# A change to a kernel

A Trainium2 kernel in raw Bass. Each change is traced through the code before it is run; then its result is given, and at the end why.

## The inputs

From the reference program:

~~~python
D_MODEL = 1024
BATCH = 1
SEQ = 256
DEPTH = 2
GRID_W = 64
CTX_LEN = 256
CONV_CH = 256
CONV_WIDTH = 31
NAT_HEADS = 4
NAT_HEAD_DIM = 64
NAT_W = NAT_HEADS * NAT_HEAD_DIM
NAT_KH = 8
NAT_KW = 16
FNET_GROUPS = 4
FNET_GROUP_DIM = 64
FNET_W = FNET_GROUPS * FNET_GROUP_DIM
GQA_Q_HEADS = 8
GQA_KV_HEADS = 2
GQA_HEAD_DIM = 64
GQA_Q_W = GQA_Q_HEADS * GQA_HEAD_DIM
GQA_KV_W = GQA_KV_HEADS * GQA_HEAD_DIM
GQA_WINDOW = 128
GQA_BLOCK = 128
ROPE_BASE = 10000.0
PEER_HEADS = 8
PEER_N_KEYS = 128
PEER_N_EXPERTS = PEER_N_KEYS * PEER_N_KEYS
PEER_TOPK = 16
PEER_D_KEY = 256
PEER_CHUNK = 128
N_BRANCH = 4
LN_EPS = 1e-5
NEG_INF = -1e30
DEEPNORM_ALPHA = (2 * DEPTH) ** 0.25
DEEPNORM_BETA = (8 * DEPTH) ** -0.25
IN_SIZES = (2 * CONV_CH, NAT_W, NAT_W, NAT_W, FNET_W, GQA_Q_W, GQA_KV_W, GQA_KV_W, N_BRANCH * D_MODEL)
IN_TOTAL = sum(IN_SIZES)
kernel_name = "hybrid_parallel_branch_peer_diffusion_block"
_drawn_inputs = setup_inputs
def setup_inputs(seed: int = 0) -> dict:
    key = jax.random.key(seed)
    ks = jax.random.split(key, 28)
    f32 = jnp.float32
    D = D_MODEL
    L = DEPTH
    def nrm(k, shape, s):
        return jax.random.normal(k, shape, f32) * s
    return {
        "x": nrm(ks[0], (BATCH, SEQ, D), 1.0),
        "c": nrm(ks[1], (BATCH, D), 1.0),
        "ctx": nrm(ks[2], (BATCH, CTX_LEN, D), 1.0),
        "c_ctx": nrm(ks[3], (D,), 1.0),
        "w_ada": nrm(ks[4], (L, D, 6 * D), D ** -0.5),
        "b_ada": nrm(ks[5], (L, 6 * D), 0.01),
        "w_in": nrm(ks[6], (L, D, IN_TOTAL), D ** -0.5),
        "b_in": nrm(ks[7], (L, IN_TOTAL), 0.01),
        "conv_w": nrm(ks[8], (L, CONV_WIDTH, CONV_CH), CONV_WIDTH ** -0.5),
        "conv_b": nrm(ks[9], (L, CONV_CH), 0.01),
        "conv_ln_g": 1.0 + nrm(ks[10], (L, CONV_CH), 0.1),
        "conv_ln_b": nrm(ks[11], (L, CONV_CH), 0.01),
        "nat_rpb": nrm(ks[12], (L, NAT_HEADS, 2 * NAT_KH - 1, 2 * NAT_KW - 1), 0.1),
        "gqa_sink": nrm(ks[13], (L, GQA_Q_HEADS), 1.0),
        "w_branch_a": nrm(ks[14], (L, CONV_CH, D), CONV_CH ** -0.5),
        "w_branch_b": nrm(ks[15], (L, NAT_W, D), NAT_W ** -0.5),
        "w_branch_c": nrm(ks[16], (L, FNET_W, D), FNET_W ** -0.5),
        "w_branch_d": nrm(ks[17], (L, GQA_Q_W, D), GQA_Q_W ** -0.5),
        "w_out": nrm(ks[18], (L, D, D), D ** -0.5 * DEEPNORM_BETA),
        "ln1_g": 1.0 + nrm(ks[19], (L, D), 0.1),
        "ln1_b": nrm(ks[20], (L, D), 0.01),
        "peer_wq": nrm(ks[21], (L, D, PEER_HEADS * PEER_D_KEY), D ** -0.5),
        "peer_k1": nrm(ks[22], (L, PEER_HEADS, PEER_N_KEYS, PEER_D_KEY // 2), (PEER_D_KEY // 2) ** -0.5),
        "peer_k2": nrm(ks[23], (L, PEER_HEADS, PEER_N_KEYS, PEER_D_KEY // 2), (PEER_D_KEY // 2) ** -0.5),
        "peer_u": nrm(ks[24], (L, PEER_N_EXPERTS, D), D ** -0.5),
        "peer_v": nrm(ks[25], (L, PEER_N_EXPERTS, D), DEEPNORM_BETA),
        "ln2_g": 1.0 + nrm(ks[26], (L, D), 0.1),
        "ln2_b": nrm(ks[27], (L, D), 0.01),
    }
def setup_inputs(seed=0):
    import zlib
    import numpy as np
    out = dict(_drawn_inputs(seed))
    spreads = {}
    factors = {'b_in': 4.754,
     'conv_b': 16.24,
     'conv_ln_b': 22.208,
     'nat_rpb': 5.342,
     'gqa_sink': 8.0,
     'ln2_b': 2.857}
    for name, (base, spread) in spreads.items():
        noise = np.random.default_rng([zlib.crc32(name.encode()), seed]).standard_normal(out[name].shape)
        drawn = base * np.exp(spread * noise) if base else spread * noise
        out[name] = __import__('jax').numpy.asarray(drawn.astype(out[name].dtype))
    for name, factor in factors.items():
        out[name] = (out[name] * factor).astype(out[name].dtype)
    return out
~~~

## The kernel

This version passes the check below. Parts that the changes do not touch are left out, as marked.

~~~python
import concourse.bass as bass
from concourse import mybir
from contextlib import ExitStack
F32 = mybir.dt.float32
BF16 = mybir.dt.bfloat16
U32 = mybir.dt.uint32
ALU = mybir.AluOpType
ACT = mybir.ActivationFunctionType
AX = mybir.AxisListType.X
D = 1024
P = 128
TOK = 256
TT = TOK // P
KD = D // P
DEPTH = 2
GRID_W = 64
ROWS = TOK // GRID_W
TAPS = 31
DH = 64
NAT_H, GQA_H = 4, 8
RPB_W = 31
NAT_DR = 15
NB = 4
KEPT = 3
HEADS, TOPK, NKEY = 8, 16, 128
SEG = 2 * HEADS
PAIR_B, PAIR_C = TOPK, TOPK + 7 * 8
PAIRS = PAIR_C + 8
LN_EPS = 1e-5
ALPHA = (2 * DEPTH) ** 0.25
SCALE = DH ** -0.5
LOWEST = -3.0e38
# ... lines 33 to 45 stand in the diff
SLOT = GATE_B
WAVE = TT * 2 * TOK + 2 * P + P + 2 * TOK
ADA = 8
ROW_TILES = [(0, i) for i in range(ADA, 24)] + [(1, i) for i in range(24)]
ROW_SLOTS, ROW_AT = 6, 2
LAT0, CTX0, LAT1 = 0, 1, 2
class Front:
    def __init__(self, layer, stream, units, own, tiles=tuple(range(TT)), weights=None):
        self.l, self.s, self.units, self.own, self.tiles, self.weights = layer, stream, units, own, tiles, weights
        self.t0, self.nt = tiles[0], len(tiles)
        self.cols = slice(self.t0 * P, (self.t0 + self.nt) * P)
class Back:
    def __init__(self, layer, stream, f, front, early, apart):
        self.l, self.s, self.f, self.front, self.early, self.apart = layer, stream, f, front, early, apart
UNITS_CV = [("T", 0, 0, ("cv", 0)), ("T", 0, 1, ("cv", 1)), ("T", 1, 0, ("cv", 2)), ("T", 1, 1, ("cv", 3))]
UNITS_Q = [("T", 2, 0, ("nq", 0)), ("T", 2, 1, ("nq", 1))]
UNITS_K = [("T", 3, 0, ("nk", 0)), ("T", 3, 1, ("nk", 1))]
UNITS_V = [("N", 4, 0, 0), ("N", 4, 0, 1)]
UNITS_F = [("N", 5, 1, 0), ("N", 5, 1, 1)]
UNITS_GQ = [("Q", 6, 0, ("gq", 0)), ("Q", 6, 1, ("gq", 1)), ("Q", 7, 0, ("gq", 2)), ("Q", 7, 1, ("gq", 3))]
UNITS_GKV = [("T", 8, 0, ("gk", 0)), ("V", 8, 1, 0), ("V", 8, 1, 1)]
ALL_UNITS = UNITS_CV + UNITS_Q + UNITS_K + UNITS_V + UNITS_F + UNITS_GQ + UNITS_GKV
KV_UNITS = UNITS_K + UNITS_V + UNITS_GKV
REST_UNITS = UNITS_CV + UNITS_Q + UNITS_F + UNITS_GQ
KV0 = Front(0, 1, KV_UNITS, False)
FL0 = Front(0, 0, ALL_UNITS, True)
FC0 = Front(0, 1, REST_UNITS, True)
FL1 = Front(1, 0, ALL_UNITS, True)
KV1A = Front(1, 1, UNITS_K + UNITS_V[0:1] + UNITS_GKV[0:2], False, (0,))
KV1B = Front(1, 1, UNITS_K + UNITS_V[1:2] + [UNITS_GKV[0], UNITS_GKV[2]], False, (1,), KV1A)
BL0 = Back(0, 0, LAT0, FL0, False, True)
BC0 = Back(0, 1, CTX0, FC0, False, False)
BL1 = Back(1, 0, LAT1, FL1, True, True)
OF = {LAT0: BL0, CTX0: BC0, LAT1: BL1}
BESIDE = {FC0: BL0, FL1: BC0}
VECTOR_TAPS = (FL0, FC0, FL1,)
ORDER = [LAT0, CTX0, LAT1]
SLACK = 2 * GRP
SCRIPT = [("ada", 0, 0, 4), ("norm", KV0), ("ada", 0, 4, 8), ("norm", FL0), ("front", KV0), ("front", FL0),
          ("back", BL0),
          ("norm", FC0), ("front", FC0), ("back", BC0),
          ("after", 0, 0, SLACK), ("residual", LAT0, 0), ("after", 0, 1, SLACK), ("residual", LAT0, 1),
          ("norm", FL1), ("front", FL1), ("early", BL1),
          ("after", 1, 0, SLACK), ("residual", CTX0, 0), ("norm", KV1A), ("front", KV1A), ("part", BL1),
          ("after", 1, 1, 0), ("residual", CTX0, 1),
          ("norm", KV1B), ("front", KV1B), ("back", BL1),
          ("after", 2, 0, SLACK), ("residual", LAT1, 0), ("after", 2, 1, 0), ("residual", LAT1, 1)]
SHARE = {"ada": 1.0, "ln": 1.5, "unit": 0.9, "fft": 0.9, "rope": 1.2, "job": 2.0, "conv": 1.3, "gate": 1.1, "out": 0.9,
         "sum": 1.5, "rows": 2.5, "wq": 0.95, "sel": 2.5, "res": 2.0,
         "late": 2.4, "cut": 0.8, "part": 1.2}
TILE_READY = "tile ready"
LATE = 8
BEHIND = 4
X_BANKS = {("front", "unit"): (0, 1, 4, 5), ("front", "sel"): (0, 1, 4, 5),
           ("back", "out"): (0, 1, 4, 5)}
class Weave:
    def __init__(self):
        self.seen, self.ready, self.done, self.limit = [], 0, 0, TT * P
        self.stage, self.stages = None, []
    def token(self, experts):
        self.stages.append(self.stage)
        next(experts)
        self.done += 1
    def run(self, parts, experts, tile_ready=None):
        credit = 0.0
        for what, *args in SCRIPT:
            if what == "after":
                turn, tile, slack = args
                while self.done < turn * TOK + (tile + 1) * P + slack:
                    assert self.done < min(self.ready, self.limit)
                    self.token(experts)
                continue
            for step in parts[what](*args):
                self.seen.append(step)
                self.stage = (what, step)
                if step == TILE_READY:
                    self.ready += P
                    if tile_ready:
                        tile_ready()
                    continue
                room = min(self.ready, self.limit)
                credit = credit + SHARE[step] if self.done < room else 0.0
                while credit >= 1.0 and self.done < room:
                    self.token(experts)
                    credit -= 1.0
            if what == "residual":
                self.limit += P
            self.stage = None
class Chain:
    def __init__(self, eng, sem):
        self.eng, self.sem, self.n = eng, sem, 0
    def add(self, ins):
        self.n += 1
        ins.then_inc(self.sem, 1)
# ... lines 140 to 170 left out
def front_counts(r):
    act = sum(u[0] in "TQ" for u in r.units)
    n = dict(xnT=r.nt, u_ready=r.nt, unit=len(r.units), unit_act=act, unit_dve=len(r.units) - act)
    if r.own:
        n["unit"] += 6
# ... lines 176 to 180 left out
def build(nc, x, ctx, ccols, cols_c, w_ada, w_rows, w_in, w_gate, w_out, w_q, w_key, b_in, nat_bias, gqa_sink, peer_uv0, peer_uv1,
          ident_c, wave_c, band_c, iota_c, strip_c, out):
    es = ExitStack()
    with es:
# ... lines 185 to 188 left out
        def part(of, at, shape, dt=F32):
# ... lines 190 to 197 left out
            elif len(shape) == 3:
                v = v.rearrange("p (a b c) -> p a b c", a=shape[0], b=shape[1])
            return v
        ring = sb("ring", [P, SLOTS, 2 * D])
        silu_c = part(ring[:, 1, :], 0, [KD, 32])
# ... lines 203 to 205 left out
        W = sb("W", [P, NW, SLOT])
# ... lines 207 to 301 left out
        junk = ring[:, SLOTS - 2, :].rearrange("p (h d) -> p h d", h=2)
        crow = ring[:, SLOTS - 1, :].rearrange("p (s d) -> p s d", s=2)
# ... lines 304 to 323 left out
        w_land = [sem(f"weights_landed{k}") for k in range(NW)]
# ... lines 325 to 340 left out
        class At:
            def __init__(self, base):
                self.base = base
            def __getitem__(self, n):
                return stage[n]
            def at(self, n, v):
                return v + self.base.get(n, 0)
        at_of = {}
        reached = {}
        for what, *args in SCRIPT:
# ... lines 351 to 357 left out
            if what == "front":
                adds = front_counts(key)
            elif what == "back":
# ... lines 361 to 365 left out
        expert_land = [sem(f"expert_rows_landed{k}") for k in range(SLOTS)]
        dotted = sem("half_rows_dotted")
        summed = sem("halves_summed")
        weighed = sem("groups_weighed")
        xr_land = [sem("x_rows_landed0"), sem("x_rows_landed1")]
        xb_s = sem("x_broadcast")
        gelu_s = sem("gelu_done")
        w_s = sem("expert_weights_ready")
        y_out = sem("sums_copied")
        out_s = sem("out_written")
        kept_s = [sem("even_gates_kept"), sem("odd_gates_kept")]
        block = es.enter_context(nc.Block())
        woven = {}
        def token(g, k):
            return g // NR * P + k * NR + g % NR
        def slot_of(q, n):
            whole = q * TOK + n
            return whole % SLOTS, 16 * (whole // SLOTS + 1)
        def mod_count(l, part_):
            return (1, 2)[part_] if l == 0 else 3
        def row_banks(f, tt):
            return (4, 4, 4) if f == LAT1 and tt == 0 else (2, 4, 2)
        def y_of(f, tt):
            return ysb[:, :] if tt == 0 else scratch[:, 1, :] if f == CTX0 else y_second
        def s_of(s, n, e):
            return bank((6 if s == 0 and n % 2 else 2) + e)
        def exp_of(s, n):
            if s:
                return part(scr, n % 3 * 2 * TOK, [2, TOK])
            return part(scr, n % 3 * D, [2, 2 * TOK]) if n % 3 < 2 else part(ysb, 0, [2, 2 * TOK])
        def late_exps(g):
            return part(mix, 14 * TOK, [8, P]) if g == 2 else part(scr, g * D, [8, P])
        def first_part(n):
            br, c, qt = JOBS[n]
            return yb[:, (2, 6)[br] + c, qt * P:(qt + 1) * P]
        def group_out(g):
            at = (2, 6, 8)[g]
            return yb[:, at:at + 2, :].rearrange("p c t -> p (c t)")
        def x_plan(stages):
            banks, used = [], {}
            for n in range(len(ORDER) * TOK):
                own = X_BANKS.get(stages[n], (0, 1)) if n < 2 * TOK else (2, 3) if n >= 2 * TOK + P and n % 2 else (0, 1)
                for h in range(2):
                    b = min(own, key=lambda k: used.get(k, -1)) if len(own) > 2 else own[h]
                    used[b] = len(banks)
                    banks.append(b)
            return banks
        def x_ahead(stages, n):
            return len(X_BANKS.get(stages[n], (0, 1))) - 2 if n + 1 < 2 * TOK and stages[n] == stages[n + 1] else 0
        def gate_order(b):
            return BY_SWEEP if b is BC0 else BY_TILE
        def gate_turn(b, n):
            return n + (b is BC0 and n >= AMID)
        def gate_bank(b, n, c0, c1):
            return bank(2 + gate_turn(b, n) % 4, c0, c1)
        conv_bank = 2 + AMID % 4
        def unit_bank(n, c1=TOK):
            return bank(2 + n % 2, 0, c1)
        def out_bank(m):
            return bank(m % (4 if m < KD else 2), 0, P)
        def query_pass(b):
            return 16 * (apart_turn(b) + 1)
# ... lines 428 to 434 stand in the diff
        def _(sp):
            read_by, rows_asked = [], [0]
            def wtile(reader, value, *srcs):
                n = len(read_by)
                if n >= NW:
                    sp.wait_ge(*read_by[n - NW])
                read_by.append((reader, value))
                at = 0
                for src in srcs:
                    width = src.shape[-1]
                    sp.dma_start(W[:, n % NW, at:at + width], src).then_inc(w_land[n % NW], 16)
                    at += width
                return n % NW
            def rtile():
                n = rows_asked[0]
                if n == len(ROW_TILES):
                    return
                rows_asked[0] += 1
                if n >= ROW_SLOTS:
                    sp.wait_ge(row_done, n - ROW_SLOTS + 1)
                sp.dma_start(ring[:, ROW_AT + n % ROW_SLOTS, :], w_rows[n]).then_inc(row_land[n % ROW_SLOTS], 16)
            def layer_rows(l):
                sp.dma_start(brow[:, 0:4 * P], b_in[l, C_NV * P:C_GQ * P].partition_broadcast(P)).then_inc(lrow_s, 16)
                sp.dma_start(brow[:, 4 * P:5 * P],
                             b_in[l, C_GV * P:C_GATE * P].partition_broadcast(P)).then_inc(lrow_s, 16)
                sp.dma_start(sink[:, :], gqa_sink[l].partition_broadcast(P)).then_inc(lrow_s, 16)
            def ada(l, lo, hi):
                for i in range(lo, hi):
                    wtile(ada_p, i + 1, w_ada[i])
                    if l == 0 and i == 2:
                        sp.dma_start(X[:, 1], ctx[0].rearrange("(t p) d -> p t d", p=P)).then_inc(x_land[1], 16)
                    if l == 0 and i == 7:
                        layer_rows(0)
                        sp.dma_start(X[:, 0], x[0].rearrange("(t p) d -> p t d", p=P)).then_inc(x_land[0], 16)
                        for dst, src in [(band[:, :, :], band_c), (iota[:, :], iota_c)]:
                            sp.dma_start(dst, src).then_inc(consts, 16)
                        sp.dma_start(bias[:, :, :, :], nat_bias[0]).then_inc(bias_s, 16)
            def norm(r):
                pass
            def front(r):
                a = at_of["front", r]
                if r is FL1:
                    sp.wait_ge(a["unit_dve"], a.at("unit_dve", 0))
                    layer_rows(1)
                if r.weights:
                    return
                last = a if r is not KV1A else at_of["front", KV1B]
                for n, u in enumerate(r.units):
                    if n + 1 == len(r.units) or r.units[n + 1][1] != u[1]:
                        wtile(a["unit"], last.at("unit", n + 1), w_in[r.l, u[1]])
                        if r in (KV0, FL0):
                            rtile()
                if r.own:
                    wave_slot[r] = len(read_by) % NW
                    if r.s == 0:
                        wtile(a["roped"], a.at("roped", 1), wave_c)
                    else:
                        wtile(a["unit"], a.at("unit", len(r.units) + 6), wave_c)
            def query_weights(b):
                if b is BL0:
                    sp.wait_ge(row_done, len(ROW_TILES))
                else:
                    sp.wait_ge(weighed, ORDER.index(b.f) * NG)
                for t in range(QUERY_SLOTS):
                    sp.dma_start(ring[:, query_slot(b, t), :], w_q[b.l, t]).then_inc(query_land[t], 16)
            def back(b):
                a, l = at_of["back", b], b.l
                if b.early:
                    for k in range(2):
                        sp.wait_ge(kept_s[k], 8 * KD)
                    query_weights(b)
                if b.early:
                    for j in range(KD):
                        merge_slot[j] = wtile(a["merged"], a.at("merged", 2 * j + 2), kept_gates[j],
                                              w_gate[l, j, :, TILE + 2 * P:GATE_A],
                                              w_gate[l, j, :, GATE_A + TILE + 2 * P:GATE_A + GATE_B])
                if not b.early:
                    for n, (j, g) in enumerate(gate_order(b)):
                        if n % 2 == 0:
                            tile_of = w_gate[l, j, :, GATE_A:GATE_A + GATE_B] if g else w_gate[l, j, :, 0:GATE_A]
                            wtile(a["gate"], a.at("gate", n + 2), tile_of)
                            if b is BL0:
                                for _ in range(1 if not g else 3 if j == 0 else 2):
                                    rtile()
                for t in range(4 * TT if b.apart else 4):
                    wtile(a["wo"], a.at("wo", 2 * t + 2), w_out[l, t % 4])
                    if b is BL0:
                        rtile()
                assert rows_asked[0] == len(ROW_TILES)
                if b.apart:
                    wtile(a["sc_ps"], a.at("sc_ps", 16), w_key[l])
                    if not b.early:
                        query_weights(b)
                    return
                for t in range(8):
                    wtile(a["wo"], a.at("wo", KD + 2 * t + 2), w_q[l, t])
                    if t == 2:
                        sp.wait_ge(a["xnT"], a.at("xnT", TT))
                        sp.dma_start(scr, w_key[l]).then_inc(a["kT_land"], 16)
            def early(b):
                a, before = at_of["early", b], at_of["back", BC0]
                sp.wait_ge(before["sel_s"], before.at("sel_s", 2 * TT))
                sp.dma_start(bias[:, :, :, :], nat_bias[1]).then_inc(bias_s, 16)
                for j in range(KD):
                    wtile(a["gate"], a.at("gate", 4 * j + 2), w_gate[b.l, j, :, 0:TILE + 2 * P])
                    wtile(a["gate"], a.at("gate", 4 * j + 4), w_gate[b.l, j, :, GATE_A:GATE_A + TILE + 2 * P])
            def part_(b):
                pass
            def residual(f, tt):
                if f == LAT1:
                    a = at_of["residual", f]
                    sp.wait_ge(a["x_new"], a.at("x_new", tt + 1))
                    sp.dma_start(out[0, tt * P:(tt + 1) * P], X[:, 0, tt, :]).then_inc(out_s, 16)
            for dst, src in [(cc[:, :, :], ccols), (ident[:, :], ident_c), (cols[:, :, :], cols_c), (strips[:, :], strip_c)]:
                sp.dma_start(dst, src).then_inc(first, 16)
            parts = dict(ada=ada, norm=norm, front=front, early=early, part=part_, back=back, residual=residual)
# ... lines 551 to 555 left out
        def _(pool):
# ... lines 557 to 568 left out
            def norm(r):
                for tt in r.tiles:
                    yield "ln"
            def front(r):
                for tt in r.tiles:
                    yield "ln"
                for n in range(len(r.units)):
                    for half in range(2):
                        yield "unit"
# ... lines 578 to 580 left out
                if r.own:
# ... lines 582 to 640 left out
            def ask(n):
# ... lines 642 to 650 left out
                if whole >= SLOTS:
                    pool.wait_ge(weighed, (whole - SLOTS) // GRP + 1)
                t = token(n // GRP, n % GRP)
                slot, _ = slot_of(q, n)
                if b.apart and SLOTS - QUERY_SLOTS <= n < SLOTS:
                    pool.wait_ge(a["wo"], a.at("wo", TT * KD + 16 + 2 * (n - SLOTS + QUERY_SLOTS) + 2))
                pool.indirect_dma_start(ring[:, slot, :], None, (peer_uv0, peer_uv1)[b.l],
                                        bass.IndirectOffsetOnAxis(eT[:, f % 2, t:t + 1], 0)).then_inc(expert_land[slot], 16)
            def ask_ahead():
                while asked[0] < min(weave.done + 1 + LEAD, weave.ready):
                    ask(asked[0])
                    asked[0] += 1
            def experts():
                while True:
                    ask_ahead()
                    yield
            weave.run(dict(ada=ada, norm=norm, front=front, early=early, part=part_, back=back, residual=residual), experts(), ask_ahead)
        @block.tensor
        def _(pe):
            T = nc.tensor
            tiles, landed = [0], [0] * NW
            def arrived(transfers=1):
                n = tiles[0]
                tiles[0] += 1
                landed[n % NW] += 16 * transfers
                pe.wait_ge(w_land[n % NW], landed[n % NW])
                return n % NW
            def ada_product(l, i, pb):
                s_ = arrived()
                if i >= 2:
                    pe.wait_ge(ada_c, i - 1)
                for k in range(KD):
                    last = T.matmul(PS[32 * (k % 4):32 * (k % 4) + 32, pb * 512:pb * 512 + 2 * P], silu_c[:, k, :],
                                    W[:, s_, k * 2 * P:(k + 1) * 2 * P], start=(k < 4), stop=(k >= 4))
                last.then_inc(ada_p, 1)
            def ada_turn(l, i, cb):
                pe.wait_ge(ada_c, i + 1)
                for c in range(2):
                    last = T.matmul(bank(cb, 4 * i + 2 * c, 4 * i + 2 * c + 2), stage_c[:, i % 2, c * P:(c + 1) * P],
                                    strips[:, :], start=True, stop=True)
                last.then_inc(ada_t, 1)
            def ada(l, lo, hi):
                for i in range(lo, hi):
                    ada_product(l, i, 2 + i % 2)
                    if i > lo:
                        ada_turn(l, i - 1, 4)
                    if i == hi - 1:
                        ada_turn(l, i, 4)
                    yield "ada"
            def norm(r):
                for tt in r.tiles:
                    yield "ln"
            def transposes(a, normed, tiles=tuple(range(TT)), at=(2, 4)):
                for n, tt in enumerate(tiles):
                    pe.wait_ge(normed["xn"], normed.at("xn", n + 1))
                    for k in range(KD):
                        last = T.transpose(bank(at[tt] + k // 4, (k % 4) * P, (k % 4 + 1) * P),
                                           scratch[:, tt, k * P:(k + 1) * P], ident[:, :])
                    last.then_inc(a["xnT"], 1)
                    yield "ln"
            def row(at, col):
                for k in range(KD):
                    last = T.matmul(bank(at + k // 4, (k % 4) * P, (k % 4 + 1) * P),
                                    col[:, k:k + 1].to_broadcast([P, P]), ident[:, :], start=True, stop=True)
                return last
            def norm_rows_made(l, at):
                for q in range(2):
                    row(at[q], cols[:, l, R_L1 + q * KD:R_L1 + (q + 1) * KD]).then_inc(lnrow_p, 1)
            front_slots = {}
            def front(r):
                a = at_of["front", r]
                u_ = uK if r is KV0 else uT
                if r is KV0:
                    pe.wait_ge(mod_s, 1)
                if r is KV1B:
                    norm_rows_made(1, (2, 6))
                if r is FL0:
                    for tt in r.tiles:
                        yield "ln"
                else:
                    yield from transposes(a, at_of["norm", r], r.tiles)
                pe.wait_ge(a["u_ready"], a.at("u_ready", r.nt))
                kinds = [u[0] in "TQ" for u in r.units]
                slot = None
                def evacuated(m):
                    if kinds[m]:
                        pe.wait_ge(a["unit_act"], a.at("unit_act", sum(kinds[:m + 1])))
                    else:
                        pe.wait_ge(a["unit_dve"], a.at("unit_dve", m + 1 - sum(kinds[:m + 1])))
                for n, (kind, tile, blk, dst) in enumerate(r.units):
                    if r.weights:
                        slot = front_slots[tile]
                    elif not n or r.units[n - 1][1] != tile:
                        slot = front_slots[tile] = arrived()
                    if n >= 2:
                        evacuated(n - 2)
                    for k in range(KD):
                        wk = W[:, slot, k * 2 * P:(k + 1) * 2 * P]
                        go = dict(start=(k == 0), stop=(k == KD - 1))
                        if kind in "TQ":
                            last = T.matmul(unit_bank(n, r.nt * P), wk[:, blk * P:(blk + 1) * P], u_[:, k, r.cols], **go)
                        elif kind == "N":
                            last = T.matmul(unit_bank(n), u_[:, k, dst * P:(dst + 1) * P], wk, **go)
                        else:
                            last = T.matmul(unit_bank(n, P), u_[:, k, dst * P:(dst + 1) * P], wk[:, P:2 * P], **go)
                        if k == KD // 2 - 1:
                            yield "unit"
                    last.then_inc(a["unit"], 1)
                    if r is KV0 and n == 0:
                        for _ in transposes(at_of["front", FL0], at_of["norm", FL0], FL0.tiles, (6, 0)):
                            pass
                    yield "unit"
                na, nu = sum(kinds), len(r.units)
                pe.wait_ge(a["unit_dve"], a.at("unit_dve", nu - na))
                pe.wait_ge(a["unit_act"], a.at("unit_act", na))
                if r in BESIDE:
                    b = at_of["back", BESIDE[r]]
                    pe.wait_ge(b["sel"], b.at("sel", TT))
                    T.transpose(bank(3, 0, P), isel_s[:, 0, :], ident[:, :])
                    T.transpose(bank(3, P, 2 * P), ts[:, :, :].rearrange("p h k -> p (h k)"), ident[:, :])\
                        .then_inc(b["selT"], 1)
                    pe.wait_ge(b["sel_s"], b.at("sel_s", 2 * TT))
                    yield "sel"
                    yield TILE_READY
                if not r.own:
                    return
                assert arrived() == wave_slot[r]
                x_back(4, 5)
                dft, dftg, rot, _ = waves(r)
                for q in range(4):
                    cs, ct = q // 2, q % 2
                    for tt in range(TT):
                        last = T.matmul(bank(2 + q, 0, TOK), nvf[r.s][:, tt, 2 * P + ct * P:2 * P + (ct + 1) * P],
                                        dft[:, tt, cs, :], start=(tt == 0), stop=(tt == TT - 1))
                    last.then_inc(a["unit"], 1)
                    if q % 2:
                        yield "fft"
                pe.wait_ge(a["unit_act"], a.at("unit_act", na + 4))
                for ct in range(2):
                    for cs in range(2):
                        last = T.matmul(bank(2 + ct, 0, TOK), dftg[:, cs, :], fs[:, cs, ct, :],
                                        start=(cs == 0), stop=(cs == 1))
                    last.then_inc(a["unit"], 1)
                yield "fft"
                pe.wait_ge(a["unit_act"], a.at("unit_act", na + 6))
                if r.s == 0:
                    for q in range(5):
                        last = T.matmul(PS[:, 2 * 512 + q * TOK:2 * 512 + (q + 1) * TOK], rot, gqk[:, q, :],
                                        start=True, stop=True)
                    last.then_inc(a["ropemm"], 1)
                    if r is FL0:
                        conv_mean(at_of["back", BL0], 1)
                    yield "rope"
                    if r is FL0:
                        conv_variance(at_of["back", BL0], 1)
                    pe.wait_ge(a["roped"], a.at("roped", 1))
                    yield "rope"
# ... lines 808 to 822 left out
            def gate_half(b, slot, n, k0=0, k1=KD):
                wg = W[:, slot, 0:TILE].rearrange("p (k b n) -> p k b n", k=KD, b=2)
                for k in range(k0, k1):
                    T.matmul(gate_bank(b, n, 0, TOK), wg[:, k, n % 2, :], uT[:, k, :], start=(k == 0), stop=(k == KD - 1))
            def gates(b, a, slot):
                for n, (j, g) in enumerate(gate_order(b)):
                    if n and n % 2 == 0:
                        slot = arrived()
# ... lines 831 to 837 left out
                    elif gate_turn(b, n) >= 4:
                        before = gate_turn(b, n) - 4
                        pe.wait_ge(a["merged"], a.at("merged", before + (before < AMID or b is not BC0)))
                    if n >= 2:
                        gate_half(b, slot, n, 0, KD // 2)
                    yield "gate"
                    if n >= 2:
                        gate_half(b, slot, n, KD // 2, KD)
# ... lines 846 to 850 left out
                    for k in range(YB_TILES[g]):
                        last = T.matmul(gate_bank(b, n, TOK, 2 * TOK), W[:, slot, w0 + k * P:w0 + (k + 1) * P],
# ... lines 853 to 855 left out
            def early(b):
# ... lines 857 to 859 left out
                for n in range(4 * KD):
                    g = n % 4
                    if g % 2 == 0:
                        slot = arrived()
# ... lines 864 to 867 left out
                    wg = W[:, slot, 0:TILE].rearrange("p (k b n) -> p k b n", k=KD, b=2)
# ... lines 869 to 873 left out
                    if g % 2 == 0:
                        for k in range(2):
                            last = T.matmul(bank(2 + n % 4, TOK, 2 * TOK), W[:, slot, TILE + k * P:TILE + (k + 1) * P],
# ... lines 877 to 881 left out
            def merge(a):
                for j in range(KD):
                    slot = arrived(3)
                    for m, (at, kt) in enumerate(((2, 2), (6, 4))):
# ... lines 886 to 888 left out
                        for k in range(kt):
                            w0 = KEPT * TOK + (2 * m + k) * P
                            last = T.matmul(bank(2 + n % 4, TOK, 2 * TOK), W[:, slot, w0:w0 + P], yb[:, at + k, :],
# ... lines 892 to 898 left out
            def apart(b, a):
                l = b.l
                base = TT * KD
                slot = None
                for m in range(base):
                    tt, n = m // KD, m % KD
                    if n % 2 == 0:
                        slot = arrived()
                    if m >= 4 and m != KD:
                        pe.wait_ge(a["wo_s"], a.at("wo_s", m - (3 if m < KD else 1)))
                    for k in range(KD):
                        last = T.matmul(out_bank(m), W[:, slot, k * 2 * P + n % 2 * P:k * 2 * P + (n % 2 + 1) * P],
# ... lines 911 to 922 left out
                keys = part(W[:, arrived(), :], 0, [SEG, NKEY])
                def unit(tt, u):
# ... lines 925 to 929 left out
                    for k in range(KD):
                        w0 = k * 2 * P + u % 2 * P
                        last = T.matmul(bank(2 + u % 2, 0, P), ring[:, query_slot(b, u // 2), w0:w0 + P], uT[:, k, tt * P:(tt + 1) * P],
# ... lines 933 to 954 left out
                for u in range(16):
                    unit(0, u)
# ... lines 957 to 966 left out
                for u in range(16 - BEHIND):
                    unit(1, u)
# ... lines 969 to 980 left out
                for q in range(LATE):
                    u = 16 - BEHIND + q
                    if u < 16:
                        unit(1, u)
# ... lines 985 to 1006 left out
            def back(b):
# ... lines 1008 to 1057 left out
                for n in range(0 if b.early else len(JOBS) + 3):
# ... lines 1059 to 1063 left out
                    if not b.early and 0 <= ahead < 2:
                        if not ahead:
                            begun.append(arrived())
# ... lines 1067 to 1083 left out
                slot = None
                for n in range(KD):
                    if n % 2 == 0:
                        slot = arrived()
                    if n >= 2:
                        pe.wait_ge(a["wo_s"], a.at("wo_s", n - 1))
                    for k in range(KD):
                        last = T.matmul(unit_bank(n), W[:, slot, k * 2 * P + n % 2 * P:k * 2 * P + (n % 2 + 1) * P],
# ... lines 1092 to 1118 left out
                for u in range(21):
                    if u < 16:
                        if u % 2 == 0:
                            slot = arrived()
# ... lines 1123 to 1126 left out
                        for k in range(KD):
                            last = T.matmul(bank(2 + u % 2, 0, TOK),
                                            W[:, slot, k * 2 * P + u % 2 * P:k * 2 * P + (u % 2 + 1) * P], uT[:, k, :],
# ... lines 1130 to 1161 left out
            def part_(b):
                a = at_of["part", b]
                x_back(4, 5)
                for n, (br, c, qt) in enumerate(JOBS):
# ... lines 1166 to 1168 left out
                    for e, r_ in enumerate(halves()):
                        q_ = of_q[r_, c, qt * P:(qt + 1) * P]
                        own, ctx_ = (nkb_l[r_, c, :], nkb_c[r_, c, 0:P]) if br == 0 else (gqk[r_, 4, :], gkc[r_, 0:P])
                        T.matmul(bank(2 + e, 0, TOK), q_, own, start=True, stop=True)
# ... lines 1173 to 1269 left out
            def experts():
                for q, f in enumerate(ORDER):
                    b = OF[f]
                    a = at_of["back", b]
                    def weigh(g):
# ... lines 1275 to 1278 left out
                        for h in range(2):
                            for k in range(GRP):
                                slot, _ = slot_of(q, g * GRP + k)
                                last = T.matmul(PS[k * NR:(k + 1) * NR, (6 + h) * 512:(7 + h) * 512],
                                                zcol[:, g % 2, k, NR - 1 - at:2 * NR - 1 - at],
                                                ring[:, slot, D + h * 512:D + (h + 1) * 512],
# ... lines 1285 to 1310 left out
            woven["pe"].run(dict(ada=ada, norm=norm, front=front, early=early, part=part_, back=back, residual=residual), experts())
        @block.scalar
        def _(act):
# ... lines 1314 to 1334 left out
            def norm(r):
                for tt in r.tiles:
# ... lines 1337 to 1339 left out
            def spread(a, n, tiles, t0=0):
                act.wait_ge(a["stat"], a.at("stat", n + 1))
                A(sd[:, t0:t0 + tiles], mv[:, t0:t0 + tiles, 1:2].rearrange("p t a -> p (t a)"), ACT.Sqrt, bias=eps[:, 0:1])\
                    .then_inc(a["std"], 1)
            def modulate(a, l, s, u_, shift, scale, tiles=tuple(range(TT))):
# ... lines 1345 to 1347 left out
                for n, tt in enumerate(tiles):
# ... lines 1349 to 1356 left out
            def front(r):
                a, l, s = at_of["front", r], r.l, r.s
                if r is KV1B:
                    act.wait_ge(weighed, 2 * NG)
                    norm_rows_kept(1, (2, 6))
                if r is FL0:
                    for tt in r.tiles:
                        yield "ln"
                else:
                    yield from modulate(a, l, s, uK if r is KV0 else uT, 0, 8, r.tiles)
# ... lines 1367 to 1371 left out
                for n, (kind, tile, blk, dst) in enumerate(r.units):
                    yield "unit"
                    if kind in "TQ":
                        col = R_GQ + dst[1] if kind == "Q" else 2 * tile + blk
                        act.wait_ge(a["unit"], a.at("unit", n + 1))
# ... lines 1377 to 1384 left out
                    if r is KV0 and 1 <= n < 5:
                        f_ = at_of["front", FL0]
# ... lines 1387 to 1392 left out
                    yield "unit"
# ... lines 1394 to 1397 left out
                if not r.own:
                    return
                nu = len(r.units)
                for q in range(4):
                    act.wait_ge(a["unit"], a.at("unit", nu + q + 1))
# ... lines 1403 to 1405 left out
                for q in range(2):
                    act.wait_ge(a["unit"], a.at("unit", nu + 4 + q + 1))
# ... lines 1408 to 1469 left out
            def apart(b, a):
# ... lines 1471 to 1478 left out
                def unit(tt, u):
# ... lines 1480 to 1510 left out
                for u in range(16):
# ... lines 1512 to 1515 left out
                    unit(0, u)
# ... lines 1517 to 1524 left out
                for u in range(16 - BEHIND):
                    unit(1, u)
# ... lines 1527 to 1544 left out
                for q in range(LATE):
                    u = 16 - BEHIND + q
                    if u < 16:
                        unit(1, u)
# ... lines 1549 to 1575 left out
            def back(b):
# ... lines 1577 to 1601 left out
                f_ = at_of["front", b.front]
# ... lines 1603 to 1656 left out
            def part_(b):
                a, f_ = at_of["part", b], at_of["front", b.front]
# ... lines 1659 to 1726 left out
            def experts():
                for q, f in enumerate(ORDER):
                    behind = {LAT0: CTX0}.get(f)
                    for n in range(TOK):
                        g, k = n // GRP, n % GRP
                        if k == GRP - 1:
# ... lines 1733 to 1736 left out
                            elif behind is not None:
# ... lines 1738 to 1750 left out
            woven["act"].run(dict(ada=ada, norm=norm, front=front, early=early, part=part_, back=back, residual=residual), experts())
        @block.vector
        def _(dve):
# ... lines 1754 to 1766 left out
            def spread(a, n, tiles, t0=0):
                dve.wait_ge(a["std"], a.at("std", n + 1))
                ch.link(V.reciprocal(sd[:, t0:t0 + tiles], sd[:, t0:t0 + tiles]))
            def normalised(dst, src, t):
                return V.tensor_scalar(dst, src, mv[:, t, 0:1], sd[:, t:t + 1], ALU.subtract, ALU.mult)
            def normed_rows(a, s, turn, tiles=tuple(range(TT))):
                stats([X[:, s, tt, :] for tt in tiles], a["stat"], tiles[0])
                spread(a, turn, len(tiles), tiles[0])
                for tt in tiles:
                    before = a.at("xnT", tt + 1 if a is at_of["norm", FL0] else tt + 1 - TT if len(tiles) == TT else 0)
# ... lines 1777 to 1789 left out
            def row_products():
                dve.wait_ge(crow_s, 2)
                for n, (l, i) in enumerate(ROW_TILES):
                    slot = n % ROW_SLOTS
                    dve.wait_ge(row_land[slot], 16 * (n // ROW_SLOTS + 1))
                    if n:
                        dve.wait_ge(row_done, n)
                    for c in range(2):
                        for s_ in range(2):
                            w_ = ring[:, ROW_AT + slot, c * D:(c + 1) * D]
# ... lines 1800 to 1813 left out
            def convolve(r):
                a = at_of["front", r]
                b = [b for b in OF.values() if b.front is r][0]
# ... lines 1817 to 1840 left out
            def norm(r):
                if r in (KV0, FL0):
                    dve.wait_ge(x_land[r.s], 16)
                if r is KV1A:
                    for k in range(2):
                        dve.wait_ge(kept_s[k], 8 * KD)
                yield from normed_rows(at_of["norm", r], r.s, 0, r.tiles)
            def front(r):
                a, l, s = at_of["front", r], r.l, r.s
                for tt in r.tiles:
# ... lines 1851 to 1859 left out
                def taken(n):
                    kind, tile, blk, dst = r.units[n]
                    if kind == "N":
                        dve.wait_ge(a["unit"], a.at("unit", n + 1))
                        V.tensor_tensor(nvf[s][:, dst, blk * 2 * P:(blk + 1) * 2 * P], unit_bank(n),
                                        brow[:, blk * 2 * P:(blk + 1) * 2 * P], ALU.add).then_inc(a["unit_dve"], 1)
                    elif kind == "V":
                        dve.wait_ge(a["unit"], a.at("unit", n + 1))
# ... lines 1868 to 1871 left out
                for n in range(len(r.units)):
# ... lines 1873 to 1880 left out
                    yield "unit"
# ... lines 1882 to 1885 left out
                    yield "unit"
                taken(len(r.units) - 1)
# ... lines 1888 to 1893 left out
                if not r.own:
# ... lines 1895 to 1947 left out
            def gates(b, a, beside):
# ... lines 1949 to 1963 left out
                for n in range(NB * KD):
                    if n:
                        merged(n - 1)
                    if b is BC0 and n == AMID + 1:
                        for _ in taps[b.front]:
# ... lines 1969 to 1981 left out
            def early(b):
                a = at_of["early", b]
                for _ in taps.get(b.front, ()):
# ... lines 1985 to 2020 left out
            def back(b):
# ... lines 2022 to 2079 left out
                else:
                    yield from gates(b, a, rows if b is BL0 else taps[b.front])
# ... lines 2082 to 2133 left out
            def second_selection(b, r):
                a, f = at_of["back", b], at_of["front", r]
# ... lines 2136 to 2332 left out
            def residual(f, tt):
# ... lines 2334 to 2346 left out
                own = at_of["residual", f, tt]
                dve.wait_ge(a["stat"], own.at("stat", 1))
                dve.wait_ge(a["rows2"], a.at("rows2", 3 * tt + 2))
                V.scalar_tensor_tensor(y_of(f, tt), y_of(f, tt), mv[:, 0, 0:1], two(r1), ALU.subtract, ALU.mult).then_inc(a["y_scaled"], 1)
                spread(own, 0, 1)
# ... lines 2352 to 2357 left out
            def experts():
                for q, f in enumerate(ORDER):
                    for n in range(TOK):
                        g, k = n // GRP, n % GRP
                        slot, landed = slot_of(q, n)
                        dve.wait_ge(expert_land[slot], landed)
                        for h in range(2):
                            u_half = ring[:, slot, h * 512:(h + 1) * 512]
# ... lines 2366 to 2388 left out
            woven["dve"].run(dict(ada=ada, norm=norm, front=front, early=early, part=part_, back=back, residual=residual), experts())
# ... lines 2390 to 2429 left out
def laid_out(inputs):
# ... lines 2431 to 2433 left out
    def tiles(w, width):
# ... lines 2435 to 2437 left out
    per = {n: [] for n in ("cols_c", "w_in", "w_gate", "w_out", "w_q", "w_key", "nat_bias")}
# ... lines 2439 to 2444 left out
    for l in range(DEPTH):
        w = inputs["w_in"][l]
        gq = w[:, C_GQ * P:C_GK * P].reshape(D, 2, 4, DH).transpose(0, 2, 1, 3).reshape(D, 4 * P)
        bq = inputs["b_in"][l][C_GQ * P:C_GK * P].reshape(2, 4, DH).transpose(1, 0, 2).reshape(-1)
        own = np.concatenate([w[:, 0:C_GQ * P], gq, w[:, C_GK * P:C_GATE * P]], axis=1)
        per["w_in"].append(tiles(own, 2 * P))
# ... lines 2451 to 2459 left out
        per["w_out"].append(tiles(inputs["w_out"][l], 2 * P))
        per["w_q"].append(tiles(inputs["peer_wq"][l], 2 * P))
# ... lines 2462 to 2471 left out
    out["w_ada"] = np.ascontiguousarray(tiles(inputs["w_ada"][0][:, 0:ADA * 2 * P], 2 * P))
# ... lines 2473 to 2494 left out
~~~

## The check

Each version is built for the chip and then run in the instruction-level simulator with its race detector on. The run must end, and the outputs must be finite and agree with the reference within bounds. A version can fail by a data race, a semaphore race, a deadlock, NaN or inf, wrong values, a read of memory that it has not written, or a refusal by the build. The simulator fills memory that was never written with NaN and refuses most reads of bytes that still belong to an earlier tile.

## Change 1, to the kernel above

~~~diff
--- before.py
+++ after.py
@@ -33,13 +33,13 @@
 C_NV, C_GQ, C_GK, C_GV, C_GATE = 8, 12, 16, 17, 18
 R_ADA, R_CB, R_CG, R_CLB, R_GQ, R_CW, R_L1, R_L2, R_END = 50, 98, 100, 102, 104, 108, 170, 186, 202
 GRP = 4
-SLOTS = 10
+SLOTS = 11
 QUERY_SLOTS = 8
 ZW = 63
 NG = TOK // GRP
 NR = NG // TT
-NW = 3
-LEAD = 8
+NW = 2
+LEAD = 9
 TILE = 2 * D
 GATE_A = TILE + 4 * P
 GATE_B = TILE + 6 * P
@@ -428,7 +428,7 @@
         def apart_turn(b):
             return [c for c in OF.values() if c.apart].index(b)
         def norm_rows(l):
-            return ring[:, (0, 2)[l], :].rearrange("p (r d) -> p r d", r=2)
+            return ring[:, (0, 2 * TOK % SLOTS)[l], :].rearrange("p (r d) -> p r d", r=2)
         def query_slot(b, t):
             return (ORDER.index(b.f) * TOK + SLOTS - QUERY_SLOTS + t) % SLOTS
         @block.sync
~~~

### Trace

1. Hunk by hunk.
   - `SLOTS` 10 to 11: the expert ring `ring[P, SLOTS, 2D]`, `expert_land`, `slot_of`, `query_slot`, and `junk`/`crow` at the last two slots.
   - `NW` 3 to 2: the weight ring `W[P, NW, SLOT]`, `w_land`, the `read_by[n - NW]` wait, and `landed` on PE.
   - `LEAD` 8 to 9: how far Pool asks ahead.
   - `norm_rows(1)`: ring slot 2 becomes `2 * TOK % SLOTS`.

2. Space. `part` defaults to F32, and ring tiles take w_ada-like F32 rows; a ring slot is 2·1024·4 = 8192 B per partition. A `W` slot is 2816·4 = 11264 B. The net change is 3072 B less, if both are F32. No space problem arises.

3. Ring wrap. Does an ask overwrite live rows? `pool.wait_ge(weighed, (whole - SLOTS) // GRP + 1)` waits for the group holding token whole−11, which is the previous owner of the slot. For whole = 11 it waits for group 0; for whole = 512 it is 501//4+1 = 126. The last, whole = 767, gives 756//4+1 = 190. The landing count is `16 * (whole // SLOTS + 1)`, one semaphore per slot. Closed by the wait.

4. `LEAD`. Pool asks up to n = done + 9, so n − 11 = done − 2. Before it was done + 8 − 10 = done − 2. The group demanded is unchanged relative to progress, so no new wait on unfinished groups arises.

5. Query slots and norm rows. LAT0: `(0 + 3 + t) % 11` is 3..10; the free slots are 0, 1, 2 for experts 0..2. Row tiles use 2..7, `junk` 9, `crow` 10. Slot 2 now lies outside the query range, so could expert 2 overtake a row tile? Its selection needs the query weights, which SP issues after `sp.wait_ge(row_done, len(ROW_TILES))`; that orders it. LAT1: 515 % 11 = 9, so the slots are 9, 10, 0..5; the free ones are 6, 7, 8, and `norm_rows(1)` is 512 % 11 = 6. It is outside the query set and is expert 512's slot, and it is filled only after `act.wait_ge(weighed, 2 * NG)`. The ask side guard `SLOTS - QUERY_SLOTS <= n < SLOTS` gives n = 3..10 with t = n − 3, matching `2 * (n - SLOTS + QUERY_SLOTS) + 2`. Consistent.

6. `W` ring, ordinary stream. Tile n waits for tile n−2's reader. For ada: tile 2 waits `ada_p` 1, and PE's `ada_product(0)` needs only tile 0. For FL0, each tile's reader is its own last unit, then the wave tile waits for the tile two before it. PE's `assert arrived() == wave_slot[r]` still agrees, both being n % NW. These progress with two slots. The row tiles queued behind gate tiles depend on left-out DVE lines, so that is not judged.

7. `W` ring, tiles held across two fronts. Which tiles outlive one pass? `last = a if r is not KV1A else at_of["front", KV1B]` releases KV1A's tiles only at KV1B's unit counts. KV1A's units are K (2, tile 3), V (1, tile 4), GKV (2, tile 8). The boundary test fires at n = 1, 2, 4, so SP loads three tiles, call them T, T+1, T+2, with release values KV1B unit 2, 3, 5. KV1B returns at `if r.weights: return` and PE reuses `front_slots[tile]`, so all three have to be resident together.

8. Run with NW = 2. T and T+1 wait for tiles before KV1A, which finish. For T+2, `sp.wait_ge(*read_by[n - NW])` is T's entry: `unit` at KV1B base + 2. On PE, KV1A's units 0..2 use T and T+1; at n = 3 the tile is 8, so `slot = front_slots[tile] = arrived()` waits on `w_land` for T+2, which SP has not issued. KV1B follows KV1A in `SCRIPT` on the same PE stream, so its unit 2 cannot issue. Could another increment lift `unit`? The front `unit` increments shown are PE matmuls' `then_inc(a["unit"], 1)`, all behind this wait, and `at` adds a base that counts KV1A's five units before KV1B. So SP waits on PE and PE on SP. With NW = 3, T+2 waited on the tile before T, which closed normally.

9. Could slack elsewhere free SP? The wait sits in SP's own program order, with nothing conditional around it. The cycle holds on every schedule.

10. Remaining holders. `begun.append(arrived())` takes one gate tile early in `back`; the merge takes one slot per j. Neither is seen to need three slots.

11. Weighing. The ring enlargement is consistent and orders its reuse. The `NW` cut leaves two slots for three tiles that KV1A and KV1B share, a certain circular wait in layer 1; no earlier printed line produces a race or bad value. The forecast is a hang at KV1A's fourth unit.

Verdict before the run: it deadlocks (chance of passing: 3 in 100).

### Result

The version deadlocked.

~~~text
DeadlockException: Deadlock detected!
simulate(): machine quiescent with 10 timeline(s) still parked — deadlock:
  Core 0: PE waits for SP, SP waits for PE.
  Core 0: PE is stuck at I-9660 (EventSemaphore, just before kernel.py:751): weights_landed1 (Sem107) is 864 and must be >= 880. SP I-372 (DMACopy, kernel.py:445) would add 16, but SP is stuck at it; 16 more instructions would add to it.
  Core 0: SP is stuck at I-372 (DMACopy, kernel.py:445): unit (Sem139) is 78 and must be >= 82. PE I-9673 (Matmult, kernel.py:751) would add 1, but comes 11 instructions after I-9660, where PE is stuck; 6 more instructions would add to it.
  Core 0: ACT is stuck at I-14898 (Activation, kernel.py:1383): unit (Sem139) is 78 and must be >= 79. PE I-9673 (Matmult, kernel.py:751) would add 1, but comes 11 instructions after I-9660, where PE is stuck; 6 more instructions would add to it.
  Core 0: DVE is stuck at I-21043 (CustomDveAnt, kernel.py:2367): x_broadcast (Sem217) is 816 and must be >= 817. PE I-9667 (Matmult, kernel.py:1268) would add 1, but comes 6 instructions after I-9660, where PE is stuck; 719 more instructions would add to it.
  Core 0: PL is stuck at I-2113 (RegisterMo
~~~

## Trying a fix

Steps 7 and 8 found it: SP at line 445 needs `unit` 82, KV1B's second, but has 78, KV1A's third, while PE needs `weights_landed1` 880 and has 864. The ACT, DVE and truncated PL entries follow. KV1B should load its own tiles, sparing a third `W` slot.

~~~diff
--- before.py
+++ after.py
@@ -73,5 +73,5 @@
 FL1 = Front(1, 0, ALL_UNITS, True)
 KV1A = Front(1, 1, UNITS_K + UNITS_V[0:1] + UNITS_GKV[0:2], False, (0,))
-KV1B = Front(1, 1, UNITS_K + UNITS_V[1:2] + [UNITS_GKV[0], UNITS_GKV[2]], False, (1,), KV1A)
+KV1B = Front(1, 1, UNITS_K + UNITS_V[1:2] + [UNITS_GKV[0], UNITS_GKV[2]], False, (1,))
 BL0 = Back(0, 0, LAT0, FL0, False, True)
 BC0 = Back(0, 1, CTX0, FC0, False, False)
@@ -479,8 +479,7 @@
                 if r.weights:
                     return
-                last = a if r is not KV1A else at_of["front", KV1B]
                 for n, u in enumerate(r.units):
                     if n + 1 == len(r.units) or r.units[n + 1][1] != u[1]:
-                        wtile(a["unit"], last.at("unit", n + 1), w_in[r.l, u[1]])
+                        wtile(a["unit"], a.at("unit", n + 1), w_in[r.l, u[1]])
                         if r in (KV0, FL0):
                             rtile()
~~~

KV1A's third tile now waits for KV1A unit 2, which PE issues before needing that tile. KV1B's three loads match three `arrived()` calls, with releases at its units 2, 3 and 5. No SBUF is added. Left for this run to test are layer 1's merge and `apart` on two slots, the moved `norm_rows(1)`, and any left-out line that reads `weights`. The printed readers agree, so passing is likely. Chance of passing: 85 in 100.

The patched version passed the check.

The run confirms that layer 1 completes with `SLOTS = 11`, `NW = 2` and `LEAD = 9`, and that the left-out lines tolerate a KV1B without `weights`; the patched version was not run on a chip. The patch cures the circular wait. It gives up KV1B's reuse of KV1A's three weight tiles, so SP loads tiles 3, 4 and 8 again. The printed `if r.weights` branches and `front_slots` now serve nothing and could be removed, unless a left-out line uses them.

## Why change 1 failed

The rule that decides the case is that the wait for a ring slot's reuse must not depend on work that itself needs the load behind that wait. It comes from the code, where SP and PE each run in program order. Before the change, `NW = 3` protected these lines with exactly as many slots as KV1A and KV1B shared tiles. A chip would hang too: the Trainium skill on debugging hangs names unsatisfiable semaphore waits as a cause (not run there).

The trace in hindsight. Steps 7 and 8 decided it, and the run of change 1 bears them out. Step 2's byte total was conditional on F32, and step 6 left the row tiles behind the gate tiles open because of left-out lines. The patched version keeps `SLOTS = 11`, `NW = 2` and `LEAD = 9` and passes, so under the check those doubts and step 10's remaining holders do not fail. No second fault showed.

To carry over. When a change lowers the number of slots in a weight ring, count for every run of loads how many tiles must be resident before the first release value can be reached; a tile kept for a later pass, as KV1A's are for KV1B, counts until that pass.
